# A change to a kernel

A Trainium2 kernel in raw Bass. Each change is traced through the code before it is run; then its result is given, and at the end why.

## The inputs

From the reference program:

~~~python
D_MODEL = 1024
BATCH = 1
SEQ = 256
DEPTH = 1
N_MEM = 256
ATTN_GROUPS = ((128, 1), (512, 4), (2048, 16))
N_GROUPS = len(ATTN_GROUPS)
ATTN_HEADS = 8
HEAD_DIM = 64
ATTN_WIDTH = ATTN_HEADS * HEAD_DIM
Q_BLOCK = 128
CONV_WIDTH = D_MODEL
CONV_K = 3
ATTN_COLS = N_GROUPS * 3 * ATTN_WIDTH
IN_WIDTH = ATTN_COLS + 3 * CONV_WIDTH
N_BRANCHES = 2
MEM_HEADS = 4
MEM_HEAD_DIM = 128
MEM_WIDTH = MEM_HEADS * MEM_HEAD_DIM
N_EXPERTS = 32
TOP_K = 4
D_FF = D_MODEL
SWIGLU_LIMIT = 7.0
SWIGLU_ALPHA = 1.702
MOE_BLOCK = 128
EPS = 1e-6
NEG_INF = -1e30
kernel_name = "hybrid_dilated_attn_shortconv_moe"
_drawn_inputs = setup_inputs
def setup_inputs(seed: int = 0) -> dict:
    key = jax.random.key(seed)
    ks = jax.random.split(key, 26)
    nrm = lambda k, shape, fan_in: jax.random.normal(k, shape, jnp.float32) * (fan_in ** -0.5)
    gain = lambda k, shape: 1.0 + 0.02 * jax.random.normal(k, shape, jnp.float32)
    small = lambda k, shape: 0.01 * jax.random.normal(k, shape, jnp.float32)
    L, D, E = DEPTH, D_MODEL, N_EXPERTS
    return {
        "x": jax.random.normal(ks[0], (BATCH, SEQ, D), jnp.float32),
        "mem": jax.random.normal(ks[1], (BATCH, N_MEM, D), jnp.float32),
        "norm_mix": gain(ks[2], (L, D)),
        "w_in": nrm(ks[3], (L, D, IN_WIDTH), D),
        "conv_w": nrm(ks[4], (L, CONV_K, CONV_WIDTH), CONV_K),
        "w_branch_attn": nrm(ks[5], (L, ATTN_WIDTH, D), ATTN_WIDTH),
        "w_branch_conv": nrm(ks[6], (L, CONV_WIDTH, D), CONV_WIDTH),
        "w_gate": nrm(ks[7], (L, D, N_BRANCHES * D), D),
        "b_gate": small(ks[8], (L, N_BRANCHES * D)),
        "w_out": nrm(ks[9], (L, D, D), D),
        "norm_cross": gain(ks[10], (L, D)),
        "norm_mem": gain(ks[11], (L, D)),
        "w_cq": nrm(ks[12], (L, D, MEM_WIDTH), D),
        "w_ckv": nrm(ks[13], (L, D, 2 * MEM_WIDTH), D),
        "w_co": nrm(ks[14], (L, MEM_WIDTH, D), MEM_WIDTH),
        "norm_moe": gain(ks[15], (L, D)),
        "router_w": nrm(ks[16], (L, D, E), D),
        "router_b": small(ks[17], (L, E)),
        "w_exp_gate": nrm(ks[18], (L, E, D, D_FF), D),
        "b_exp_gate": small(ks[19], (L, E, D_FF)),
        "w_exp_up": nrm(ks[20], (L, E, D, D_FF), D),
        "b_exp_up": small(ks[21], (L, E, D_FF)),
        "w_exp_down": nrm(ks[22], (L, E, D_FF, D), D_FF),
        "b_exp_down": small(ks[23], (L, E, D)),
        "norm_final": gain(ks[24], (D,)),
    }
def setup_inputs(seed=0):
    import zlib
    import numpy as np
    out = dict(_drawn_inputs(seed))
    spreads = {}
    factors = {'b_gate': 3.524,
     'norm_cross': 8.0,
     'norm_mem': 3.294,
     'b_exp_gate': 37.405,
     'b_exp_up': 53.427,
     'b_exp_down': 34.773,
     'norm_final': 8.13,
     'norm_moe': 4.132,
     'router_b': 5.78}
    for name, (base, spread) in spreads.items():
        noise = np.random.default_rng([zlib.crc32(name.encode()), seed]).standard_normal(out[name].shape)
        drawn = base * np.exp(spread * noise) if base else spread * noise
        out[name] = jnp.asarray(drawn.astype(out[name].dtype))
    for name, factor in factors.items():
        out[name] = (out[name] * factor).astype(out[name].dtype)
    return out
~~~

## The kernel

This version passes the check below. Parts that the changes do not touch are left out, as marked.

~~~python
from contextlib import ExitStack
import numpy as np
import concourse.bass as bass
from concourse import mybir
F32 = mybir.dt.float32
F32R = mybir.dt.float32r
I32 = mybir.dt.int32
ALU = mybir.AluOpType
ACT = mybir.ActivationFunctionType
AX_X = mybir.AxisListType.X
P = 128
T, D = 256, 1024
TT = T // P
DC = D // P
GROUPS, HEADS, HD = 3, 8, 64
AW = HEADS * HD
DILATION = (1, 4, 16)
WINDOW_STEPS = 128
PAIRS = HEADS // 2
CONV_K = 3
MH, MHD = 4, 128
E, TOPK, FF = 32, 4, 1024
SLOTS = 64
LIMIT, ALPHA, EPS = 7.0, 1.702, 1e-6
SENTINEL, TAKEN = -3.0e38, -3.3e38
MASKED = 1e30
KEYS1, KEYS0 = GROUPS * T, GROUPS * P
SCORES = KEYS1 + KEYS0
BLOCKS = SCORES // P
C_IDENT = 0
C_DIST = C_IDENT + P
C_BEFORE = C_DIST + SCORES
C_ONES = C_BEFORE + P
C_SLOT = C_ONES + P
C_PICK = C_SLOT + 2 * SLOTS
C_SLOPE = C_PICK + 3 * SLOTS
C_ALL = C_SLOPE + HEADS
V_MEM, V_MIX, V_CROSS = 0, DC, 2 * DC
V_BGATE = 3 * DC
V_CONV = V_BGATE + 2 * DC
V_ALL = V_CONV + CONV_K * DC
def constants():
# ... lines 43 to 53 left out
    c[:, C_SLOT:C_SLOT + 2 * SLOTS] = np.tile(np.arange(SLOTS), 2)[None, :]
# ... lines 55 to 58 left out
def build(nc, io):
    ctx = ExitStack()
    with ctx:
        def sb(name, shape, dt=F32):
            return ctx.enter_context(nc.sbuf_tensor(name, shape, dt))
        def sem(name):
            return ctx.enter_context(nc.semaphore(name))
        SLOT_N = DC * 512
        ring = sb("ring", [P, 6 * SLOT_N])
        ring_at = nc.sbuf_base - 6 * SLOT_N * 4
        def slot(s):
            return ring[:, s * SLOT_N:(s + 1) * SLOT_N]
        const = sb("const", [P, C_ALL])
        ident = const[:, C_IDENT:C_IDENT + P]
        h = sb("h", [P, TT, D])
        xT = sb("xT", [P, DC, T])
# ... lines 75 to 86 left out
        small = sb("small", [P, 64])
        wr = sb("wr", [P, DC, E])
        rb = sb("rb", [P, E])
        g_moe = sb("g_moe", [P, DC])
        rounds_i = sb("rounds_i", [P, 1], I32)
        mem_in = v[:, :, :, :].rearrange("p g a n -> p (g a n)")[:, 0:TT * D].rearrange("p (a d) -> p a d", a=TT)
        normed = qk[:, 1, :, :, :].rearrange("p g a t -> p (g a t)")[:, 0:TT * D].rearrange("p (a d) -> p a d", a=TT)
        vec_rows = prob[0:V_ALL, 0:P]
        PIECE_N = DC * 256
        land = [ring[:, n * PIECE_N:(n + 1) * PIECE_N].rearrange("p (c n) -> p c n", c=DC) for n in range(6)]
# ... lines 97 to 104 left out
        gc_sb = sb("gc_sb", [P, 2, T])
        conv_z = sb("conv_z", [P, 2, T + CONV_K - 1])
        flat_q = qk[:, 0, :, :, :].rearrange("p g a t -> p (g a t)")
        mixT = flat_q[:, 0:DC * T].rearrange("p (c t) -> p c t", c=DC)
# ... lines 109 to 122 left out
        chosen = flat_pt[:, 128:128 + TT * E].rearrange("p (a e) -> p a e", a=TT)
        gate_w = flat_pt[:, 256:256 + TT * E].rearrange("p (a e) -> p a e", a=TT)
        place = sb("place", [P, TT, E + 2])
        f = 0
        def region(n):
            nonlocal f
            f += n
            assert f <= 2 * DC * T
            return flat_g[:, f - n:f]
# ... lines 132 to 141 left out
        bias = [ycT[:, 4 * u:4 * u + 4, :].rearrange("p c t -> p (c t)") for u in range(2)]
        b_down = kmT[0:E, :, :].rearrange("p m t -> p (m t)")
        gate_wT = vm[0:E, 0, 0:TT * P].rearrange("p (a t) -> p a t", a=TT)
        outp = qk[:, 0, :, :, :].rearrange("p g a t -> p (g a t)")[:, 0:TT * D].rearrange("p (a d) -> p a d", a=TT)
        g_fin = flat_v[:, 2 * MH * T:2 * MH * T + D]
        ps = ctx.enter_context(nc.psum_tensor("ps", [P, 8 * 512], F32))
        def bank(b, lo=0, n=512):
            return ps[:, b * 512 + lo:b * 512 + lo + n]
# ... lines 150 to 158 left out
        rounds_f = small[:, 61:64]
        s_ident, s_const, s_vec, s_x, s_mem, s_wr, s_bd, s_gfin = (sem(n) for n in (
            "ident_loaded", "const_loaded", "vec_loaded", "x_loaded", "mem_loaded", "router_loaded", "down_bias_loaded", "final_gain_loaded"))
        s_ckv = [sem(f"ckv_loaded{n}") for n in range(2)]
        s_in = [sem(f"w_in_loaded{n}") for n in range(6)]
        s_piece = [sem(f"piece_loaded{n}") for n in range(5)]
        s_hi, s_lo = sem("hi_parts_ready"), sem("lo_parts_ready")
        s_xhi, s_xlo = sem("x_hi_ready"), sem("x_lo_ready")
        s_branch = sem("w_branch_loaded")
# ... lines 168 to 187 left out
        s_cs, s_cm, s_ce, s_cn, s_ct, s_cpt, s_cv, s_co_t = (sem(n) for n in (
            "cross_scores", "cross_max", "cross_exp", "cross_prob", "cross_turned", "cross_probT",
            "cross_out", "cross_outT"))
        s_seed, s_w, s_wT = sem("sum_seeded"), sem("token_weights_ready"), sem("token_weights_turned")
        s_lg, s_top, s_ex, s_sel, s_pos, s_route = (sem(n) for n in (
            "logits_ready", "top_ready", "top_exp_ready", "chosen_ready", "positions_ready", "routes_ready"))
# ... lines 194 to 202 left out
        FREE = 1
        UNITS_A = 6 * GROUPS
        UNITS_B = UNITS_A + 5 * PAIRS
        UNITS_M = UNITS_B + 4
        COPIED_B = 2 + UNITS_A + 4 * PAIRS
        PART_SLOT = (1, 2, 3, 4, 5, 0)
        w_in = io["w_in"].rearrange("(c p) n -> p c n", p=P)
        w_gate = io["w_gate"].rearrange("(c p) n -> p c n", p=P)
        w_in_q = io["w_in"].rearrange("(c p) (q n) -> q p c n", p=P, n=256)
        w_gate_q = io["w_gate"].rearrange("(c p) (q n) -> q p c n", p=P, n=256)
        CONV0 = GROUPS * 3 * AW
        def cols(s, n=512):
            return slot(s)[:, 0:DC * n].rearrange("p (c n) -> p c n", c=DC)
        def rows(s):
            return slot(s).rearrange("p (c n) -> p c n", c=4)
        block = ctx.enter_context(nc.Block())
        def load_expert(sp, e, before=None):
            wg = io["w_exp_gate"][bass.ds(e, 1)].rearrange("e (p c) n -> p (e c) n", c=DC)
            wu = io["w_exp_up"][bass.ds(e, 1)].rearrange("e (p c) n -> p (e c) n", c=DC)
            wd = io["w_exp_down"][bass.ds(e, 1)].rearrange("e (b p j) n -> p b (e j) n", b=2, j=4)
            parts = [wg[:, 0:4, :], wg[:, 4:8, :], wu[:, 0:4, :], wu[:, 4:8, :], wd[:, 0, :, :], wd[:, 1, :, :]]
            if before is None:
                free = ((s_unit, 2 + UNITS_B + 2), (s_unit, 2 + UNITS_M), (s_hp, 2), (s_hp, 4), (s_unit, 2 + UNITS_M + 2), (s_hp, 4 + 2 * TT))
            else:
                free = ((s_half, 3 * before - 2), (s_gate, before), (s_half, 3 * before - 1), (s_up, before),
                        (s_half, 3 * before), (s_y, before))
            for k in range(6):
                sp.wait_ge(*free[k])
                sp.dma_start(rows(PART_SLOT[k]), parts[k]).then_inc(s_slot[k], 16)
        @block.sync
        def _(sp):
            sp.dma_start(h[:, :, :], io["x"].rearrange("(a p) d -> p a d", p=P)).then_inc(s_x, 16)
            for n in range(6):
                sp.dma_start(land[n], w_in_q[n]).then_inc(s_in[n], 16)
            sp.dma_start(const[:, P:], io["const"][:, P:]).then_inc(s_const, 16)
            with sp.Fori(0, GROUPS - 1) as g:
                for n in range(6):
                    sp.wait_ge(s_lo, 2 * (6 * g + n) + 2)
                    sp.dma_start(land[n], w_in_q[bass.ds(6 * g + 6 + n, 1)].rearrange("q p c n -> p (q c) n"))\
                        .then_inc(s_in[n], 16)
            def load_pieces(i, cut_before):
                for n in range(5):
                    src = w_in_q[bass.ds(CONV0 // 256 + 4 * n + i, 1)] if n < 3 else \
                        w_gate_q[bass.ds(4 * (n - 3) + i, 1)]
                    sp.wait_ge(s_lo, cut_before(n))
                    sp.dma_start(land[n], src.rearrange("q p c n -> p (q c) n")).then_inc(s_piece[n], 16)
            load_pieces(0, lambda n: 2 * (6 * GROUPS - 6 + n) + 2)
            with sp.Fori(0, PAIRS - 1) as i:
                load_pieces(i + 1, lambda n: 2 * (6 * GROUPS + 5 * i + n) + 2)
            sp.wait_ge(s_lo, 2 * UNITS_B)
            sp.dma_start(rows(0), io["w_branch_attn"].rearrange("(c p) n -> p c n", p=P)).then_inc(s_branch, 16)
            for n in range(2):
                sp.dma_start(rows(1 + n), io["w_branch_conv"].rearrange("(b c p) n -> b p c n", b=2, p=P)[n])\
                    .then_inc(s_branch, 16)
            sp.wait_ge(s_unit, 2 + UNITS_B)
            sp.dma_start(mem_in, io["mem"].rearrange("(a p) d -> p a d", p=P)).then_inc(s_mem, 16)
            for n in range(2):
                sp.dma_start(cols(3 + n), io["w_out"].rearrange("(c p) n -> p c n", p=P)[:, :, n * 512:(n + 1) * 512])\
                    .then_inc(s_wout[n], 16)
            sp.wait_ge(s_conv, FREE + PAIRS)
            sp.dma_start(cols(5), io["w_cq"].rearrange("(c p) n -> p c n", p=P)).then_inc(s_cq, 16)
            sp.wait_ge(s_mixp, DC)
            for n in range(2):
                sp.dma_start(cols(1 + n), io["w_ckv"].rearrange("(c p) n -> p c n", p=P)[:, :, n * 512:(n + 1) * 512])\
                    .then_inc(s_ckv[n], 16)
            sp.dma_start(rows(0), io["w_co"].rearrange("(c p) n -> p c n", p=P)).then_inc(s_co, 16)
            load_expert(sp, 0)
            with sp.Fori(1, E) as e:
                load_expert(sp, e, e)
            sp.wait_ge(s_rounds, 1)
            rounds = sp.value_load(rounds_i[0:1, 0:1], min_val=1, max_val=T // SLOTS)
            with sp.If(rounds > 1):
                with sp.Fori(1, rounds) as r:
                    with sp.Fori(0, E) as e:
                        load_expert(sp, e, E * r + e)
            for tt in range(TT):
                sp.wait_ge(s_out, tt + 1)
                sp.dma_start(io["out"][tt * P:(tt + 1) * P, :], outp[:, tt, :]).then_inc(s_store, 16)
            sp.wait_ge(s_store, 16 * TT)
        @block.gpsimd
        def _(pool):
            nc.gpsimd.memset(stage_q, 0.0).then_inc(s_zero, 1)
            nc.gpsimd.memset(conv_z[:, :, 0:CONV_K - 1], 0.0).then_inc(s_zero, 1)
            nc.gpsimd.memset(logit[:, :, E:E + 4], SENTINEL).then_inc(s_zero, 1)
            nc.gpsimd.memset(wanted[:, :, 4:8], SENTINEL).then_inc(s_zero, 1)
            nc.gpsimd.memset(place[:, :, E:E + 2], -1.0).then_inc(s_zero, 1)
            pool.wait_ge(s_zero, 5)
            pool.wait_ge(s_evac, 2 + UNITS_A)
            with pool.Fori(0, PAIRS) as i:
                for u in range(2):
                    rs = slice(u * HD, (u + 1) * HD)
                    pool.wait_ge(s_score, 2 * i + u + 1)
                    nc.gpsimd.tensor_copy(stage_q[rs, u, :, :], qk[rs, 0, :, bass.ds(i, 1), :]).then_inc(s_stage, 1)
                    pool.wait_ge(s_stage, 2 * i + u + 1)
            pool.wait_ge(s_unit, 2 + UNITS_M)
            for u in range(2):
                nc.gpsimd.memset(bias[u], 0.0).then_inc(s_zero, 1)
            pool.wait_ge(s_zero, 7)
            def load_bias(u, e):
                for k, name in enumerate(("b_exp_gate", "b_exp_up")):
                    pool.dma_start(bias[u][k:k + 1, :], io[name][bass.ds(e, 1), :]).then_inc(s_bias[u], 16)
            for u in range(2):
                load_bias(u, u)
            with pool.Fori(1, E // 2) as i:
                for u in range(2):
                    pool.wait_ge(s_up, 2 * i + u - 1)
                    load_bias(u, 2 * i + u)
            pool.wait_ge(s_rounds, 1)
            rounds = pool.value_load(rounds_i[0:1, 0:1], min_val=1, max_val=T // SLOTS)
            with pool.If(rounds > 1):
                with pool.Fori(1, rounds) as r:
                    with pool.Fori(0, E // 2) as i:
                        for u in range(2):
                            pool.wait_ge(s_up, E * r + 2 * i + u - 1)
                            load_bias(u, 2 * i + u)
        @block.tensor
        def _(pe):
            def turn_vectors():
                pe.wait_ge(s_ident, 16)
                pe.wait_ge(s_vec, 16 * 5)
                nc.tensor.transpose(bank(2, 0, V_ALL), vec_rows, ident[0:V_ALL, 0:V_ALL]).then_inc(s_vecT, 1)
            def turn_normed(k):
                for tt in range(TT):
                    pe.wait_ge(s_nrm, TT * k + tt + 1)
                    for c in range(DC):
                        last = nc.tensor.transpose(bank(4 + 2 * tt, c * P, P), normed[:, tt, c * P:(c + 1) * P], ident)
                    last.then_inc(s_trn, 1)
            def project_T(b, w, c0, src):
                for j in range(2):
                    for c in range(DC):
                        last = nc.tensor.matmul(bank(b, j * T, T), w[:, c, c0 + j * P:c0 + (j + 1) * P], src[:, c, :],
                                                start=(c == 0), stop=(c == DC - 1))
                return last
            def project(b, w, tt, src):
                for c in range(DC):
                    last = nc.tensor.matmul(bank(b), src[:, c, tt * P:(tt + 1) * P], w[:, c, :],
                                            start=(c == 0), stop=(c == DC - 1))
                return last
# ... lines 341 to 345 left out
            PARTS = ((0, 0), (0, 1), (1, 0))
            def project_cut(b, k, transposed, cut_before):
                for j in range(2):
                    for half in range(2):
                        if j == 0:
                            pe.wait_ge(s_lo, cut_before + half + 1)
                        for c in range(4 * half, 4 * half + 4):
                            for wp, xp in PARTS:
                                w, x = cut[:, k, wp, c, :], x_part[xp][:, c, :]
                                s_, m_ = (w[:, j * P:(j + 1) * P], x) if transposed else (x[:, j * P:(j + 1) * P], w)
                                last = nc.tensor.matmul(bank(b, j * T, T), s_, m_, start=(c == 0 and wp + xp == 0),
                                                        stop=(c == DC - 1 and wp == 1))
                return last
# ... lines 359 to 364 left out
            def scores(i, u):
                pe.wait_ge(s_stage, 2 * i + u + 1)
                pe.wait_ge(s_scread, FREE + 2 * i + u)
                for g in range(GROUPS):
                    nc.tensor.matmul(ps[:, 2 * 512 + g * T:2 * 512 + (g + 1) * T], stage_q[:, u, g, P:T],
                                     qk[:, 1, g, bass.ds(i, 1), :], start=True, stop=True)
                for g in range(GROUPS):
                    last = nc.tensor.matmul(bank(4, g * P, P), stage_q[:, u, g, 0:P],
                                            qk[:, 1, g, bass.ds(i, 1), 0:P], start=True, stop=True)
                last.then_inc(s_score, 1)
            def turn_probs(i, u):
                pe.wait_ge(s_prob, 2 * (2 * i + u) + 2)
                pe.wait_ge(s_ya, FREE + 2 * i + u)
                for b in range(BLOCKS):
                    last = nc.tensor.transpose(bank(5, b * P, P), prob[:, b * P:(b + 1) * P], ident)
                last.then_inc(s_ptp, 1)
            def attend(i, u):
                pe.wait_ge(s_pt, 2 * i + u + 1)
                for tt, (b0, kts) in enumerate(((2 * GROUPS, 1), (0, 2))):
                    for g in range(GROUPS):
                        for kt in range(kts):
                            last = nc.tensor.matmul(
                                bank(7, 256 + tt * HD, HD), probT[:, b0 + g * kts + kt, :],
                                v[:, g, kt, bass.ds(2 * HD * i + u * HD, HD)],
                                start=(g == 0 and kt == 0), stop=(g == GROUPS - 1 and kt == kts - 1))
                last.then_inc(s_pv, 1)
            def unit(i, n, k):
                if n == 4:
                    pe.wait_ge(s_xc, i + 1)
                elif n == 3:
                    pe.wait_ge(s_evac, 2 + UNITS_A + 4 * i + 2)
                else:
                    pe.wait_ge(s_evac, 2 + UNITS_A + 4 * i - 1 + n)
                project_cut(k, k, True, 2 * (UNITS_A + 5 * i + n)).then_inc(s_unit, 1)
            with pe.Fori(0, PAIRS // 2) as ii:
                for q in range(2):
# ... lines 401 to 413 left out
            for j in range(4):
                for tt in range(TT):
                    last = nc.tensor.transpose(bank(2, j * T + tt * P, P), ya[:, tt, j * P:(j + 1) * P], ident)
            last.then_inc(s_yat, 1)
            pe.wait_ge(s_branch, 16 * 3)
# ... lines 419 to 455 left out
            for tt in range(TT):
                for m in range(MH):
                    last = nc.tensor.matmul(bank(2 + 2 * tt, m * T, T), qcT[:, m, tt * P:(tt + 1) * P], kmT[:, m, :],
                                            start=True, stop=True)
                last.then_inc(s_cs, 1)
            for tt in range(TT):
                pe.wait_ge(s_cn, tt + 1)
                for m in range(MH):
                    for b in range(TT):
                        last = nc.tensor.transpose(bank((6, 2)[tt], (m * TT + b) * P, P),
                                                   pc[:, tt, m, b * P:(b + 1) * P], ident)
                last.then_inc(s_ct, 1)
                pe.wait_ge(s_cpt, tt + 1)
# ... lines 469 to 478 left out
                        last = nc.tensor.matmul(bank(4 + 2 * tt + half), ocT[:, tt, m, :],
                                                rows(0)[:, m, half * 512:(half + 1) * 512],
                                                start=(m == 0), stop=(m == MH - 1))
                    last.then_inc(s_hp, 1)
            pe.wait_ge(s_h, 2 * 2 * TT)
            for tt in range(TT):
                for half in range(2):
                    last = nc.tensor.matmul(bank(2 * tt + half), ident, h[:, tt, half * 512:(half + 1) * 512],
                                            start=True, stop=False, skip_group_check=True)
            turn_normed(3)
            pe.wait_ge(s_xT, 4 * TT)
            pe.wait_ge(s_wr, 48)
            for tt in range(TT):
                for c in range(DC):
                    last = nc.tensor.matmul(bank(6, tt * E, E), xT[:, c, tt * P:(tt + 1) * P], wr[:, c, :],
                                            start=(c == 0), stop=(c == DC - 1))
            last.then_inc(s_lg, 1)
            pe.wait_ge(s_sel, TT)
            before, ones = const[:, C_BEFORE:C_BEFORE + P], const[:, C_ONES:C_ONES + P]
            nc.tensor.matmul(bank(7, 0, E), before, chosen[:, 0, :], start=True, stop=True)
            nc.tensor.matmul(bank(7, E, E), ones, chosen[:, 0, :], start=True, stop=False)
            nc.tensor.matmul(bank(7, E, E), before, chosen[:, 1, :], start=False, stop=True)
            nc.tensor.matmul(bank(7, 2 * E, E), ones, chosen[:, 0, :], start=True, stop=False)
            nc.tensor.matmul(bank(7, 2 * E, E), ones, chosen[:, 1, :], start=False, stop=True).then_inc(s_pos, 1)
            def gather(count):
                pe.wait_ge(s_pick, 2 * count)
                for c in range(DC):
                    for tt in range(TT):
                        last = nc.tensor.matmul(bank(6, c * SLOTS, SLOTS), normed[:, tt, c * P:(c + 1) * P],
                                                pick[:, tt, :], start=(tt == 0), stop=(tt == TT - 1))
                last.then_inc(s_gat, 1)
            def wide(b, k0, u, w0, row, count):
                for half in range(2 if row is not None else 0):
                    nc.tensor.matmul(bank(b)[half * SLOTS:(half + 1) * SLOTS, :],
                                     const[:, C_PICK + row * SLOTS:C_PICK + (row + 1) * SLOTS],
                                     bias[u][:, half * 512:(half + 1) * 512], start=True, stop=False)
                for part in range(2):
                    pe.wait_ge(s_slot[k0 + part], 16 * count)
                    for j in range(4):
                        for half in range(2):
                            last = nc.tensor.matmul(bank(b)[half * SLOTS:(half + 1) * SLOTS, :],
                                                    w0(part, j), rows(PART_SLOT[k0 + part])[:, j, half * 512:(half + 1) * 512],
                                                    start=(row is None and part == 0 and j == 0),
                                                    stop=(part == 1 and j == 3))
                    if part == 0:
                        last.then_inc(s_half, 1)
                return last
            def expert_body(u, count, pairs, gathers):
                pe.wait_ge(s_xg, gathers)
                pe.wait_ge(s_bias[u], 32 * pairs)
                wide(4, 0, u, lambda part, j: xg[:, 4 * part + j, :], 0, count).then_inc(s_gate, 1)
                wide(5, 2, u, lambda part, j: xg[:, 4 * part + j, :], 1, count).then_inc(s_up, 1)
                pe.wait_ge(s_spr, 2 * count)
                for tt in range(TT):
                    last = nc.tensor.transpose(bank(7, tt * P, P), spread[:, tt, :], ident)
                last.then_inc(s_sprt, 1)
                gather(gathers + 1)
                pe.wait_ge(s_hdn, count)
                pe.wait_ge(s_xg, gathers + 1)
                for j in range(4):
                    last = nc.tensor.transpose(bank(6, j * P, P),
                                               hdn.rearrange("p (n j) -> p j n", j=4)[:, j, :], ident)
                last.then_inc(s_ht, 1)
                pe.wait_ge(s_hT, count)
                pe.wait_ge(s_sprT, count)
                wide(7, 4, u, lambda part, j: hdnT[:, j, part * SLOTS:(part + 1) * SLOTS], None, count).then_inc(s_y, 1)
                pe.wait_ge(s_ysb, count)
                for tt in range(TT):
                    for half in range(2):
                        rs = slice(half * SLOTS, (half + 1) * SLOTS)
                        last = nc.tensor.matmul(bank(2 * tt + half), spreadT[rs, tt, :], y_sb[rs, :],
                                                start=False, stop=False, skip_group_check=True)
                last.then_inc(s_sum, 1)
            gather(1)
            pe.wait_ge(s_bd, 16)
            pe.wait_ge(s_w, 1)
            for tt in range(TT):
                last = nc.tensor.transpose(bank(7, 128 + tt * P, P)[0:E, :], gate_w[:, tt, :], ident)
            last.then_inc(s_seed, 1)
            pe.wait_ge(s_wT, 1)
            for tt in range(TT):
                for half in range(2):
                    last = nc.tensor.matmul(bank(2 * tt + half), gate_wT[:, tt, :],
                                            b_down[:, half * 512:(half + 1) * 512],
                                            start=False, stop=False, skip_group_check=True)
            last.then_inc(s_seed, 1)
            with pe.Fori(0, E // 2) as i:
                for u in range(2):
                    expert_body(u, 2 * i + u + 1, i + 1, 2 * i + u + 1)
            pe.wait_ge(s_rounds, 1)
            rounds = pe.value_load(rounds_i[0:1, 0:1], min_val=1, max_val=T // SLOTS)
            with pe.If(rounds > 1):
                with pe.Fori(1, rounds) as r:
                    gather((E + 1) * r + 1)
                    with pe.Fori(0, E // 2) as i:
                        for u in range(2):
                            expert_body(u, E * r + 2 * i + u + 1, E // 2 * r + i + 1, (E + 1) * r + 2 * i + u + 1)
        @block.scalar
        def _(act):
            act.nop().then_inc(s_evac, 2)
            act.dma_start(ident, io["const"][:, 0:P]).then_inc(s_ident, 16)
            for row, name, n in ((V_MEM, "norm_mem", DC), (V_MIX, "norm_mix", DC), (V_CROSS, "norm_cross", DC),
                                 (V_BGATE, "b_gate", 2 * DC), (V_CONV, "conv_w", CONV_K * DC)):
                act.dma_start(vec_rows[row:row + n, :], io[name].rearrange("(a n) -> a n", n=P)).then_inc(s_vec, 16)
            act.dma_start(wr[:, :, :], io["router_w"].rearrange("(p c) e -> p c e", c=DC)).then_inc(s_wr, 16)
            act.dma_start(rb[:, :], io["router_b"].rearrange("(a e) -> a e", a=1).to_broadcast([P, E])).then_inc(s_wr, 16)
            act.dma_start(g_moe[:, :], io["norm_moe"].rearrange("(p c) -> p c", c=DC)).then_inc(s_wr, 16)
            def sumsq_std(k, src):
                for tt in range(TT):
                    nc.scalar.activation(normed[:, tt, :], src(tt), ACT.Square,
                                         accum_out=sumsq[:, tt:tt + 1]).then_inc(s_sq, 1)
                act.wait_ge(s_var, k + 1)
                nc.scalar.activation(std, var, ACT.Sqrt).then_inc(s_std, 1)
            def copy_unit(n, dst, src):
                act.wait_ge(s_unit, 2 + n)
                nc.scalar.copy(dst, src).then_inc(s_evac, 1)
            two = "p (a t) -> p a t"
            def evac_a(g, n):
                act.wait_ge(s_unit, 2 + 6 * g + n + 1)
                if n < 4:
                    dst = qk[:, n // 2, bass.ds(g, 1), 2 * (n % 2):2 * (n % 2) + 2, :]
                    src = bank(n % 2).rearrange("p (g a t) -> p g a t", g=1, a=2)
                else:
                    dst = v[:, bass.ds(g, 1), :, (n - 4) * 256:(n - 3) * 256]
                    src = bank(n % 2).rearrange("p (g a n) -> p g a n", g=1, a=2)
                nc.scalar.copy(dst, src).then_inc(s_evac, 1)
            act.wait_ge(s_x, 16)
            sumsq_std(0, lambda tt: h[:, tt, :])
            for tt in range(TT):
                act.wait_ge(s_xT, tt + 1)
                nc.scalar.copy(xT_hi[:, :, tt * P:(tt + 1) * P], x_whole[:, :, tt * P:(tt + 1) * P]).then_inc(s_xhi, 1)
            def high(k, src):
                for half in range(2):
                    cs = slice(4 * half, 4 * half + 4)
                    nc.scalar.copy(cut[:, k, 0, cs, :], src[:, cs, :]).then_inc(s_hi, 1)
            with act.Fori(0, GROUPS) as g:
                for n in range(6):
# ... lines 616 to 621 left out
            def exps(i, u):
                act.wait_ge(s_nmax, 2 * i + u + 1)
                for tt, cs in ((0, slice(KEYS1, SCORES)), (1, slice(0, KEYS1))):
                    nc.scalar.activation(prob[:, cs], prob[:, cs], ACT.Exp, bias=nmax[:, u, tt:tt + 1],
                                         scale=HD ** -0.5, accum_out=psum_[:, u, tt:tt + 1]).then_inc(s_prob, 1)
            def copy_probs(i, u):
                act.wait_ge(s_ptp, 2 * i + u + 1)
                nc.scalar.copy(probT[:, :, :], ps[:, 5 * 512:5 * 512 + SCORES].rearrange("p (b q) -> p b q", q=P))\
                    .then_inc(s_pt, 1)
            def high_b(i, n, k):
                act.wait_ge(s_piece[n], 16 * i + 16)
                act.wait_ge(s_unit, 2 + UNITS_A + 5 * i + n - 1)
                high(k, land[n])
            def gate(i, b, k):
                act.wait_ge(s_unit, 2 + UNITS_A + 5 * i + 4 + b)
                for j in range(2):
                    ins = nc.scalar.activation(gates[:, b, bass.ds(2 * i + j, 1), :],
                                               bank(k, j * T, T).rearrange("p (a t) -> p a t", a=1),
                                               ACT.Sigmoid, bias=vecs[:, bass.ds(V_BGATE + b * DC + j + 2 * i, 1)])
                ins.then_inc(s_evac, 1)
            with act.Fori(0, PAIRS // 2) as ii:
# ... lines 643 to 658 left out
            act.wait_ge(s_yat, 1)
            nc.scalar.copy(yaT, ps[:, 2 * 512:4 * 512].rearrange("p (j t) -> p j t", j=4)).then_inc(s_yaT, 1)
            act.wait_ge(s_mem, 16)
            sumsq_std(1, lambda tt: mem_in[:, tt, :])
# ... lines 663 to 665 left out
            for j in range(2):
                copy_unit(UNITS_B + 1 + j, kmT[:, 2 * j:2 * j + 2, :], bank(j).rearrange(two, a=2))
            for tt in range(TT):
                copy_unit(UNITS_B + 3 + tt, vm[:, tt, :], bank(tt))
            for j in range(2):
                copy_unit(UNITS_M + 1 + j, qcT[:, 2 * j:2 * j + 2, :], bank(j).rearrange(two, a=2))
            for tt in range(TT):
                act.wait_ge(s_cm, tt + 1)
                for m in range(MH):
                    nc.scalar.activation(pc[:, tt, m, :], bank(2 + 2 * tt, m * T, T), ACT.Exp,
                                         bias=cneg[:, tt, m:m + 1], scale=MHD ** -0.5,
                                         accum_out=csum[:, tt, m:m + 1]).then_inc(s_ce, 1)
            for tt in range(TT):
                act.wait_ge(s_ct, tt + 1)
                nc.scalar.copy(pcT[:, tt, :, :, :], bank((6, 2)[tt], 0, 1024)
                               .rearrange("p (m b t) -> p m b t", m=MH, b=TT)).then_inc(s_cpt, 1)
                act.wait_ge(s_cv, tt + 1)
                nc.scalar.copy(ocT[:, tt, :, :], bank(tt).rearrange("p (m t) -> p m t", m=MH)).then_inc(s_co_t, 1)
            act.wait_ge(s_h, 4 * TT)
            sumsq_std(3, lambda tt: h[:, tt, :])
            act.dma_start(g_fin, io["norm_final"].rearrange("(a d) -> a d", a=1).to_broadcast([P, D])).then_inc(s_gfin, 16)
            act.dma_start(b_down, io["b_exp_down"]).then_inc(s_bd, 16)
            act.wait_ge(s_top, 1)
            for tt in range(TT):
                nc.scalar.activation(gate_w[:, tt, :], logit[:, tt, 0:E], ACT.Exp,
                                     bias=topneg[:, tt:tt + 1]).then_inc(s_ex, 1)
            act.wait_ge(s_seed, 1)
            nc.scalar.copy(gate_wT, bank(7, 128, TT * P)[0:E, :].rearrange("p (a t) -> p a t", a=TT)).then_inc(s_wT, 1)
            def expert_body(count):
                act.wait_ge(s_g, count)
                nc.scalar.activation(act_s, act_g, ACT.Sigmoid, scale=ALPHA).then_inc(s_sig, 1)
                act.wait_ge(s_sprt, FREE + count)
                nc.scalar.copy(spreadT, bank(7, 0, TT * P).rearrange("p (a t) -> p a t", a=TT)).then_inc(s_sprT, 1)
                act.wait_ge(s_ht, count)
                nc.scalar.copy(hdnT, bank(6).rearrange("p (j s) -> p j s", j=4)).then_inc(s_hT, 1)
                act.wait_ge(s_y, count)
                nc.scalar.copy(y_sb, bank(7)).then_inc(s_ysb, 1)
            with act.Fori(0, E // 2) as i:
                for u in range(2):
                    expert_body(2 * i + u + 1)
            act.wait_ge(s_sum, E)
            act.wait_ge(s_rounds, 1)
            rounds = act.value_load(rounds_i[0:1, 0:1], min_val=1, max_val=T // SLOTS)
            with act.If(rounds > 1):
                with act.Fori(1, rounds) as r:
                    with act.Fori(0, E // 2) as i:
                        for u in range(2):
                            expert_body(E * r + 2 * i + u + 1)
                    act.wait_ge(s_sum, E * r + E)
            sumsq_std(4, lambda tt: bank(2 * tt, 0, D))
        @block.vector
        def _(dve):
            steps = [0]
            def link(ins):
                steps[0] += 1
                ins.then_inc(s_dve, 1)
                dve.wait_ge(s_dve, steps[0])
            def norm(k, src, permuted=False):
                dve.wait_ge(s_sq, TT * (k + 1))
                nc.vector.tensor_scalar(var, sumsq, 1.0 / D, EPS, ALU.mult, ALU.add).then_inc(s_var, 1)
                dve.wait_ge(s_std, k + 1)
                link(nc.vector.reciprocal(rstd, std))
                for tt in range(TT):
                    dst, x = normed[:, tt, :], src(tt)
                    if permuted:
                        dst = dst.rearrange("t (c p) -> t c p", c=DC)
                        x = x.rearrange("t (p c) -> t c p", c=DC)
                    nc.vector.tensor_scalar(dst, x, rstd[:, tt:tt + 1], None, ALU.mult).then_inc(s_nrm, 1)
            def gained(k, dst, gain):
                for tt in range(TT):
                    dve.wait_ge(s_trn, TT * k + tt + 1)
                    nc.vector.tensor_tensor(dst[:, :, tt * P:(tt + 1) * P],
                                            bank(4 + 2 * tt, 0, D).rearrange("p (c t) -> p c t", c=DC),
                                            gain.rearrange("p (c o) -> p c o", o=1).to_broadcast([P, DC, P]),
                                            ALU.mult).then_inc(s_xT, 1)
            dve.nop().then_inc(s_scread, FREE)
# ... lines 742 to 745 left out
            norm(0, lambda tt: h[:, tt, :])
            gained(0, x_whole, vecs[:, V_MIX:V_MIX + DC])
            for tt in range(TT):
                ts = slice(tt * P, (tt + 1) * P)
# ... lines 750 to 752 left out
            def low(k, src, m):
                for half in range(2):
                    cs = slice(4 * half, 4 * half + 4)
                    dve.wait_ge(s_hi, 2 * m + half + 1)
                    nc.vector.tensor_tensor(cut[:, k, 1, cs, :], src[:, cs, :], cut[:, k, 0, cs, :].bitcast(F32),
                                            ALU.subtract).then_inc(s_lo, 1)
            with dve.Fori(0, GROUPS) as g:
                for n in range(6):
                    low(n % 2, land[n], 6 * g + n)
            def soft(i, u, n):
                dve.wait_ge(s_score, 2 + 2 * i + u + 1)
                slope = const[:, bass.ds(C_SLOPE + u + 2 * i, 1)]
                for cs, b in ((slice(0, KEYS1), 2), (slice(KEYS1, SCORES), 4)):
                    ins = nc.vector.scalar_tensor_tensor(
                        out=prob[:, cs], in0=const[:, C_DIST + cs.start:C_DIST + cs.stop], scalar=slope,
                        in1=bank(b, 0, cs.stop - cs.start), op0=ALU.mult, op1=ALU.add)
                ins.then_inc(s_scread, 1)
# ... lines 770 to 774 left out
            def take_out(i, u, n):
                dve.wait_ge(s_prob, 2 * (2 * i + u) + 2)
                n(nc.vector.reciprocal(rinv[:, u, :], psum_[:, u, :]))
                dve.wait_ge(s_pv, 2 * i + u + 1)
                for tt in range(TT):
                    ins = nc.vector.tensor_scalar(ya[:, tt, bass.ds(2 * HD * i + u * HD, HD)],
                                                  bank(7, 256 + tt * HD, HD), rinv[:, u, tt:tt + 1], None, ALU.mult)
                ins.then_inc(s_ya, 1)
# ... lines 783 to 785 left out
            with dve.Fori(0, PAIRS // 2) as ii:
                for q in range(2):
                    i = 2 * ii + q
                    k = [0]
                    def n(ins):
                        k[0] += 1
                        ins.then_inc(s_dve, 1)
                        dve.wait_ge(s_dve, base + per * i + k[0])
# ... lines 794 to 801 left out
                    dve.wait_ge(s_evac, 2 + UNITS_A + 4 * i + 2)
                    nc.vector.tensor_tensor(conv_z[:, :, CONV_K - 1:], bank(q).rearrange("p (a t) -> p a t", a=2),
                                            gc_sb[:, :, :], ALU.mult).then_inc(s_xc, 1)
                    low(q, land[4], UNITS_A + 5 * i + 4)
                    dve.wait_ge(s_xc, i + 1)
                    for tap in range(CONV_K):
                        for j in range(2):
                            w = vecs[:, bass.ds(V_CONV + tap * DC + j + 2 * i, 1)]
                            z = conv_z[:, j:j + 1, tap:tap + T]
                            y = ycT[:, bass.ds(2 * i + j, 1), :]
# ... lines 812 to 822 left out
            for m in range(DC):
# ... lines 824 to 830 left out
                if m == 3:
                    norm(1, lambda tt: mem_in[:, tt, :])
            gained(1, memT, vecs[:, V_MEM:V_MEM + DC])
            for half in range(2):
                for tt in range(TT):
# ... lines 836 to 839 left out
            norm(2, lambda tt: h[:, tt, :])
            gained(2, xT, vecs[:, V_CROSS:V_CROSS + DC])
            for tt in range(TT):
                dve.wait_ge(s_cs, tt + 1)
# ... lines 844 to 846 left out
            for tt in range(TT):
                dve.wait_ge(s_ce, MH * (tt + 1))
                link(nc.vector.reciprocal(cinv[:, tt, :], csum[:, tt, :]))
                nc.vector.tensor_tensor(pc[:, tt, :, :], pc[:, tt, :, :],
                                        cinv[:, tt, :].rearrange("p (m o) -> p m o", o=1).to_broadcast([P, MH, T]),
                                        ALU.mult).then_inc(s_cn, 1)
            for tt in range(TT):
# ... lines 854 to 857 left out
            dve.wait_ge(s_h, 4 * TT)
            norm(3, lambda tt: h[:, tt, :], permuted=True)
            dve.wait_ge(s_wr, 48)
            gained(3, xT, g_moe[:, :])
            dve.wait_ge(s_lg, 1)
            for tt in range(TT):
                ins = nc.vector.tensor_tensor(logit[:, tt, 0:E], bank(6, tt * E, E), rb[:, :], ALU.add)
            link(ins)
            for tt in range(TT):
# ... lines 867 to 878 left out
            dve.wait_ge(s_ex, TT)
            link(nc.vector.tensor_tensor(gate_w[:, :, :], gate_w[:, :, :], chosen[:, :, :], ALU.mult))
            link(nc.vector.tensor_reduce(topsum, gate_w[:, :, :], AX_X, ALU.add))
            link(nc.vector.reciprocal(topinv, topsum))
            for tt in range(TT):
                ins = nc.vector.tensor_scalar(gate_w[:, tt, :], gate_w[:, tt, :], topinv[:, tt:tt + 1], None, ALU.mult)
            ins.then_inc(s_w, 1)
            dve.wait_ge(s_w, 1)
            dve.wait_ge(s_pos, 1)
            for tt in range(TT):
# ... lines 889 to 897 left out
            nc.vector.tensor_copy(rounds_i[:, :], rounds_f[:, 2:3]).then_inc(s_rounds, 1)
            slots1, slots2 = const[:, C_SLOT:C_SLOT + SLOTS], const[:, C_SLOT:C_SLOT + 2 * SLOTS]
            def picks(e):
                for tt in range(TT):
                    nc.vector.tensor_scalar(pick[:, tt, :], slots1, place[:, tt, bass.ds(e, 1)], None, ALU.is_equal)\
                        .then_inc(s_pick, 1)
            def spreads(e):
                for tt in range(TT):
                    nc.vector.tensor_scalar(spread[:, tt, :], slots2, place[:, tt, bass.ds(e, 1)],
                                            gate_w[:, tt, bass.ds(e, 1)], ALU.is_equal, ALU.mult).then_inc(s_spr, 1)
            def take_gathered(gathers):
                dve.wait_ge(s_gat, gathers)
                nc.vector.tensor_tensor(xg[:, :, :], bank(6).rearrange("p (c s) -> p c s", c=DC),
                                        g_moe[:, :].rearrange("p (c o) -> p c o", o=1).to_broadcast([P, DC, SLOTS]),
                                        ALU.mult).then_inc(s_xg, 1)
            def expert_body(e, count, gathers):
                picks(e + 1)
                dve.wait_ge(s_sprt, count)
                spreads(e)
                dve.wait_ge(s_gate, count)
                nc.vector.tensor_scalar(act_g, bank(4), LIMIT, None, ALU.min).then_inc(s_g, 1)
                dve.wait_ge(s_sig, count)
                nc.vector.tensor_tensor(act_s, act_g, act_s, ALU.mult)
                dve.wait_ge(s_up, count)
                ins = nc.vector.tensor_scalar(act_l, bank(5), -LIMIT, LIMIT, ALU.max, ALU.min)
                ins.then_inc(s_lin, 1)
                dve.wait_ge(s_lin, count)
                nc.vector.scalar_tensor_tensor(out=hdn, in0=act_l, scalar=1.0, in1=act_s, op0=ALU.add, op1=ALU.mult)\
                    .then_inc(s_hdn, 1)
                take_gathered(gathers + 1)
# ... lines 928 to 952 left out
_IN = ("x", "mem", "norm_mix", "w_in", "conv_w", "w_branch_attn", "w_branch_conv", "w_gate", "b_gate", "w_out",
       "norm_cross", "norm_mem", "w_cq", "w_ckv", "w_co", "norm_moe", "router_w", "router_b",
       "w_exp_gate", "b_exp_gate", "w_exp_up", "b_exp_up", "w_exp_down", "b_exp_down", "norm_final")
def kernel(**inputs):
    import concourse.bacc as bacc
    from concourse.bass_utils import run_bass_kernel_spmd
    nc = bacc.Bacc("TRN2", target_bir_lowering=False, num_devices=1)
    arrays, io = {}, {}
    for name in _IN:
        a = np.ascontiguousarray(inputs[name])
        if name != "norm_final":
            a = a.reshape(a.shape[1:])
        if name == "conv_w":
            a = a.reshape(-1)
        arrays[f"in_{name}"] = a
    arrays["in_const"] = constants()
    for key, a in arrays.items():
        io[key[3:]] = nc.dram_tensor(key, a.shape, F32, kind="ExternalInput").ap()
    io["out"] = nc.dram_tensor("out_h", (T, D), F32, kind="ExternalOutput").ap()
    build(nc, io)
    r = run_bass_kernel_spmd(nc, [arrays], core_ids=[0])
    return r.results[0]["out_h"].reshape(inputs["x"].shape)
~~~

## The check

Each version is built for the chip and then run in the instruction-level simulator with its race detector on. The run must end, and the outputs must be finite and agree with the reference within bounds. A version can fail by a data race, a semaphore race, a deadlock, NaN or inf, wrong values, a read of memory that it has not written, or a refusal by the build. The simulator fills memory that was never written with NaN and refuses most reads of bytes that still belong to an earlier tile.

## Change 1, to the kernel above

~~~diff
--- before.py
+++ after.py
@@ -232,9 +232,16 @@
         @block.sync
         def _(sp):
             sp.dma_start(h[:, :, :], io["x"].rearrange("(a p) d -> p a d", p=P)).then_inc(s_x, 16)
+            sp.dma_start(ident, io["const"][:, 0:P]).then_inc(s_ident, 16)
+            for row, name, n in ((V_MEM, "norm_mem", DC), (V_MIX, "norm_mix", DC), (V_CROSS, "norm_cross", DC),
+                                 (V_BGATE, "b_gate", 2 * DC), (V_CONV, "conv_w", CONV_K * DC)):
+                sp.dma_start(vec_rows[row:row + n, :], io[name].rearrange("(a n) -> a n", n=P)).then_inc(s_vec, 16)
             for n in range(6):
                 sp.dma_start(land[n], w_in_q[n]).then_inc(s_in[n], 16)
             sp.dma_start(const[:, P:], io["const"][:, P:]).then_inc(s_const, 16)
+            sp.dma_start(wr[:, :, :], io["router_w"].rearrange("(p c) e -> p c e", c=DC)).then_inc(s_wr, 16)
+            sp.dma_start(rb[:, :], io["router_b"].rearrange("(a e) -> a e", a=1).to_broadcast([P, E])).then_inc(s_wr, 16)
+            sp.dma_start(g_moe[:, :], io["norm_moe"].rearrange("(p c) -> p c", c=DC)).then_inc(s_wr, 16)
             with sp.Fori(0, GROUPS - 1) as g:
                 for n in range(6):
                     sp.wait_ge(s_lo, 2 * (6 * g + n) + 2)
@@ -249,9 +256,10 @@
             load_pieces(0, lambda n: 2 * (6 * GROUPS - 6 + n) + 2)
             with sp.Fori(0, PAIRS - 1) as i:
                 load_pieces(i + 1, lambda n: 2 * (6 * GROUPS + 5 * i + n) + 2)
-            sp.wait_ge(s_lo, 2 * UNITS_B)
+            sp.wait_ge(s_lo, 2 * UNITS_B - 6)
             sp.dma_start(rows(0), io["w_branch_attn"].rearrange("(c p) n -> p c n", p=P)).then_inc(s_branch, 16)
             for n in range(2):
+                sp.wait_ge(s_lo, 2 * UNITS_B - 2 + 2 * n)
                 sp.dma_start(rows(1 + n), io["w_branch_conv"].rearrange("(b c p) n -> b p c n", b=2, p=P)[n])\
                     .then_inc(s_branch, 16)
             sp.wait_ge(s_unit, 2 + UNITS_B)
@@ -500,6 +508,18 @@
             nc.tensor.matmul(bank(7, E, E), before, chosen[:, 1, :], start=False, stop=True)
             nc.tensor.matmul(bank(7, 2 * E, E), ones, chosen[:, 0, :], start=True, stop=False)
             nc.tensor.matmul(bank(7, 2 * E, E), ones, chosen[:, 1, :], start=False, stop=True).then_inc(s_pos, 1)
+            pe.wait_ge(s_bd, 16)
+            pe.wait_ge(s_w, 1)
+            for tt in range(TT):
+                last = nc.tensor.transpose(bank(4, tt * P, P)[0:E, :], gate_w[:, tt, :], ident)
+            last.then_inc(s_seed, 1)
+            pe.wait_ge(s_wT, 1)
+            for tt in range(TT):
+                for half in range(2):
+                    last = nc.tensor.matmul(bank(2 * tt + half), gate_wT[:, tt, :],
+                                            b_down[:, half * 512:(half + 1) * 512],
+                                            start=False, stop=False, skip_group_check=True)
+            last.then_inc(s_seed, 1)
             def gather(count):
                 pe.wait_ge(s_pick, 2 * count)
                 for c in range(DC):
@@ -550,18 +570,6 @@
                                                 start=False, stop=False, skip_group_check=True)
                 last.then_inc(s_sum, 1)
             gather(1)
-            pe.wait_ge(s_bd, 16)
-            pe.wait_ge(s_w, 1)
-            for tt in range(TT):
-                last = nc.tensor.transpose(bank(7, 128 + tt * P, P)[0:E, :], gate_w[:, tt, :], ident)
-            last.then_inc(s_seed, 1)
-            pe.wait_ge(s_wT, 1)
-            for tt in range(TT):
-                for half in range(2):
-                    last = nc.tensor.matmul(bank(2 * tt + half), gate_wT[:, tt, :],
-                                            b_down[:, half * 512:(half + 1) * 512],
-                                            start=False, stop=False, skip_group_check=True)
-            last.then_inc(s_seed, 1)
             with pe.Fori(0, E // 2) as i:
                 for u in range(2):
                     expert_body(u, 2 * i + u + 1, i + 1, 2 * i + u + 1)
@@ -576,13 +584,6 @@
         @block.scalar
         def _(act):
             act.nop().then_inc(s_evac, 2)
-            act.dma_start(ident, io["const"][:, 0:P]).then_inc(s_ident, 16)
-            for row, name, n in ((V_MEM, "norm_mem", DC), (V_MIX, "norm_mix", DC), (V_CROSS, "norm_cross", DC),
-                                 (V_BGATE, "b_gate", 2 * DC), (V_CONV, "conv_w", CONV_K * DC)):
-                act.dma_start(vec_rows[row:row + n, :], io[name].rearrange("(a n) -> a n", n=P)).then_inc(s_vec, 16)
-            act.dma_start(wr[:, :, :], io["router_w"].rearrange("(p c) e -> p c e", c=DC)).then_inc(s_wr, 16)
-            act.dma_start(rb[:, :], io["router_b"].rearrange("(a e) -> a e", a=1).to_broadcast([P, E])).then_inc(s_wr, 16)
-            act.dma_start(g_moe[:, :], io["norm_moe"].rearrange("(p c) -> p c", c=DC)).then_inc(s_wr, 16)
             def sumsq_std(k, src):
                 for tt in range(TT):
                     nc.scalar.activation(normed[:, tt, :], src(tt), ACT.Square,
@@ -690,7 +691,7 @@
                 nc.scalar.activation(gate_w[:, tt, :], logit[:, tt, 0:E], ACT.Exp,
                                      bias=topneg[:, tt:tt + 1]).then_inc(s_ex, 1)
             act.wait_ge(s_seed, 1)
-            nc.scalar.copy(gate_wT, bank(7, 128, TT * P)[0:E, :].rearrange("p (a t) -> p a t", a=TT)).then_inc(s_wT, 1)
+            nc.scalar.copy(gate_wT, bank(4, 0, TT * P)[0:E, :].rearrange("p (a t) -> p a t", a=TT)).then_inc(s_wT, 1)
             def expert_body(count):
                 act.wait_ge(s_g, count)
                 nc.scalar.activation(act_s, act_g, ACT.Sigmoid, scale=ALPHA).then_inc(s_sig, 1)
~~~

### Trace

1. The hunks in order.
   - Sync queue start: the loads of `ident`, the five `vec_rows` pieces, `wr`, `rb` and `g_moe` are added, on `s_ident`, `s_vec`, `s_wr`.
   - Sync queue, branch weights: one wait of `2 * UNITS_B` on `s_lo` becomes `2 * UNITS_B - 6`, then `2 * UNITS_B - 2 + 2 * n` per block. Ring slots 0, 1, 2.
   - Tensor queue: the seeding block (`s_bd`, `s_w`, `s_seed`, `s_wT`, banks 0 to 3) moves from after `gather(1)` to right after the `s_pos` matmul. Its transposes go to bank 4, columns 0 to 255, instead of bank 7, columns 128 to 383.
   - Scalar queue: the nine start loads are removed, and the `gate_wT` copy reads bank 4.

2. Start loads. Each old load appears once on the sync queue, so the totals are `s_ident` 16, `s_vec` 80, `s_wr` 48. The printed waits are `pe.wait_ge(s_ident, 16)`, `pe.wait_ge(s_vec, 16 * 5)`, `pe.wait_ge(s_wr, 48)` and `dve.wait_ge(s_wr, 48)`. Could a partial count satisfy one of them? The Trainium skill (DMA: Bandwidth & Descriptors) states that DMAs sharing a semaphore can fill an intermediate count from different transfers. Every one of these waits asks for the full total, which no subset reaches, so completion order among them does not matter. No wait precedes these loads on the sync queue, so none can be held back.

3. Destinations of the moved loads. `V_CONV` = 24 + 16 = 40 and `V_ALL` = 64, so `vec_rows` is `prob[0:64, 0:128]`, with rows 0-7, 8-15, 16-23, 24-39 and 40-63 written once each. `const[:, P:]` is disjoint from `ident`. `wr`, `rb` and `g_moe` are allocations of their own. Is a plain fp32 copy legal here? There is no cast, accumulate or transpose, and `to_broadcast` repeats only the source. Both sync and scalar queues are hardware-generated queues by the same skill page, so the move asks for no new capability. The first reuse of `prob` is `soft`, whose printed wait is on `s_score`; scores need projections made from `x_whole`, which is scaled by `vecs`. The evacuation of `vecs` is in a left-out part, but the reader `turn_vectors` keeps its full waits.

4. Waits lost from the scalar queue. The removed lines held only DMA issues and increments, with no wait. `act.nop().then_inc(s_evac, 2)` remains, and the next printed act wait is `s_x` 16, still incremented by the first sync DMA. Nothing on act depended on having issued them.

5. Branch weights: geometry. `SLOT_N` = 4096 words and `PIECE_N` = 2048 words. Slot 0 covers `land[0]`, `land[1]`; slot 1 covers `land[2]`, `land[3]`; slot 2 covers `land[4]`, `land[5]`. `UNITS_A` = 18, `UNITS_B` = 38. `low(k, src, m)` adds two to `s_lo` per unit, so unit m is finished at 2m + 2.
   - First pair, i = 0: units 18 to 22, finished at 38, 40, 42, 44, 46.
   - Middle pair, i = 2: units 28 to 32, finished at 58 to 66; the last piece load waits for 66.
   - Last pair, i = 3: units 33 to 37, finished at 68, 70, 72, 74, 76.

6. Does each write follow its readers?
   - `rows(0)` now waits for 70: `land[0]` was finished at 68, `land[1]` at 70.
   - `rows(1)` waits for 76 - 2 = 74: `land[2]` at 72, `land[3]` at 74.
   - `rows(2)` waits for 76: `land[4]` at 76. `land[5]` is filled only in the first phase, units up to 17, finished by 36.

   The other reader of a piece is `high` on the scalar engine. `low` waits `s_hi, 2 * m + half + 1` before it increments, so each `s_lo` count implies that the scalar copy of the same half has completed. Is the unit order on the vector queue ascending? The printed `low(q, land[4], UNITS_A + 5 * i + 4)` and its `s_hi` thresholds are consistent with it. Pieces 0 to 3 of `low` sit in lines left out, and are not guessed at beyond the fact that the retained waits `2 * (6 * GROUPS + 5 * i + n) + 2` rely on that same meaning.

7. Could another buffer share slots 0 or 1 between counts 70 and 76? `cut` and the x parts are laid out in left-out lines. But each earlier pair overwrites `land[0]` to `land[3]` on the per-piece counts, so a longer-lived tenant there would be overwritten in every trip. The only half-slot not rewritten per pair is `land[5]`, and its slot keeps the old threshold of 76. The printed reader of the branch weights waits for `s_branch` 48, all three transfers, so starting one sooner exposes no partial read.

8. Seeding: can it block? PE increments `s_pos` first, then waits `s_bd` 16 and `s_w` 1. `s_bd` comes from act's `b_down` DMA, issued before `act.wait_ge(s_top, 1)`. `s_w` comes from the vector queue after `s_ex`, and is incremented before `dve.wait_ge(s_pos, 1)`. Act passes `s_top`, computes the exps, then waits `s_seed` 1, which the transposes give; its copy gives `s_wT` 1. The vector engine's `picks` can proceed meanwhile. Then `gather(1)` waits for `s_pick` 2. None of these waits on PE depends on a later PE instruction, so there is no cycle. The `s_seed` wait for 1 can be met only by the transposes, because the second increment needs `s_wT`.

9. Bank 4 before the transposes. Its previous contents come from `turn_normed(3)`, tt = 0, spanning banks 4 and 5; the reader is `gained(3, ...)` on the vector engine. PE passed `pe.wait_ge(s_xT, 4 * TT)` before the router matmuls, so that read is complete. Earlier output-projection readers precede `pe.wait_ge(s_h, 2 * 2 * TT)`. Bank 5 is not touched.

10. Bank 4 after the transposes. Act reads `bank(4, 0, TT * P)[0:E, :]`, matching 32 partitions by 256 columns. The next PE write to bank 4 is `wide(4, ...)` in the first expert body, after `pe.wait_ge(s_wT, 1)`, so act's read has finished. Are stale written-bits left? The bias matmuls in `wide` use `start=True` for both 64-partition halves, which clears them by the Trainium skill's PSUM page. While act reads bank 4, PE is stopped at `s_wT` and the vector engine reads positions in bank 7. The PSUM page makes collisions per bank and quadrant, and these banks differ.

11. Accumulators. Banks 0 to 3 were opened by `ident` times `h` with `start=True, stop=False`. The four seed matmuls use `start=False` over the same full bank widths, so they add. Nothing between clears those banks: the `turn_normed(3)` transposes go to banks 4 to 7, logits to bank 6, positions to bank 7, the seed transposes to bank 4. Running the seed before `gather(1)` only reorders disjoint banks.

12. SBUF operands of the seed. `gate_w` is final at `s_w` 1, since all `topinv` scalings precede it on the vector queue, and the printed later uses are reads. `gate_wT` reuses `vm`, whose cross-attention matmuls lie earlier on PE. `b_down` reuses `kmT`, loaded after `s_h` 8 and covered by `s_bd`. Left-out lines hold the position arithmetic; whether they use scratch elsewhere does not alter these reads as printed.

13. Later trips. For count 2 and count 32, `wide(4, ...)` follows the usual `s_xg` chain; `gather(count + 1)` and the spread transposes are unchanged. The extra rounds contain no seed, so `s_seed` ends at 2 as before.

14. Weighing. The riskiest new access is the transpose of `gate_w` into bank 4, between `gained(3)` and the first expert. It is closed in front by `pe.wait_ge(s_xT, 4 * TT)` and behind by `pe.wait_ge(s_wT, 1)`. The early write of slot 0 is closed by count 70. The residual doubt lies in left-out lines. The forecast is a pass.

Verdict before the run: it passes the check (chance of passing: 93 in 100).

### Result

The version passed the check.

## Why change 1 passed

A near version failed with a data race:

~~~text
PsumBankConflict: PSUM bank conflict (core 0): DVE READ(ps) and the earlier PE WRITE(ps) both use PSUM bank 7, partitions 0-31, and nothing orders them: the earlier instruction is PE instruction #2380 and engine DVE is only synchronized with PE instructions through #2378.
Prior Instruction I-2237 :  PE Matmult out=[dt.float32@ps_set+3840:[[4096, 32], [1, 128]]] in=[dt.float32@const_set:[[1864, 128], [1, 128]], dt.float32@probT_set+288:[[1152, 128], [1, 32]]] start_tensor_calc=True stop_tensor_calc=True is_transpose=True tile_size=(128, 32) tile_position=(0, 0)  update:S[sum_seeded]++1
[cut]
~~~

From that version to this one:

~~~diff
--- before.py
+++ after.py
@@ -512,5 +512,5 @@
             pe.wait_ge(s_w, 1)
             for tt in range(TT):
-                last = nc.tensor.transpose(bank(7, 128 + tt * P, P)[0:E, :], gate_w[:, tt, :], ident)
+                last = nc.tensor.transpose(bank(4, tt * P, P)[0:E, :], gate_w[:, tt, :], ident)
             last.then_inc(s_seed, 1)
             pe.wait_ge(s_wT, 1)
@@ -692,5 +692,5 @@
                                      bias=topneg[:, tt:tt + 1]).then_inc(s_ex, 1)
             act.wait_ge(s_seed, 1)
-            nc.scalar.copy(gate_wT, bank(7, 128, TT * P)[0:E, :].rearrange("p (a t) -> p a t", a=TT)).then_inc(s_wT, 1)
+            nc.scalar.copy(gate_wT, bank(4, 0, TT * P)[0:E, :].rearrange("p (a t) -> p a t", a=TT)).then_inc(s_wT, 1)
             def expert_body(count):
                 act.wait_ge(s_g, count)
~~~

The most fragile place is the seeding block, now directly after the matmul that increments `s_pos`. That increment lets the vector engine start reading the positions in bank 7. Earlier the block stood after `gather(1)`, whose `pe.wait_ge(s_pick, 2 * count)` asks for two picks. The vector engine makes them only after its position arithmetic, so that wait kept the bank 7 transposes behind those reads.

The near version moved the block but kept `bank(7, 128 + tt * P, P)[0:E, :]`. Its message names a PE write at offset 3840 = 7 * 512 + 256, which is the tt = 1 transpose, with the update on `sum_seeded`. The vector engine was synchronized only through PE #2378, likely the `s_pos` matmul, and the write is #2380. The positions fill columns 0 to 95 and the transposes 128 to 383. Disjoint columns do not help: by the message and the Trainium skill's PSUM page, two engines collide per bank and quadrant.

`bank(4, tt * P, P)` removes the shared bank. Bank 4 is free in front, because `pe.wait_ge(s_xT, 4 * TT)` follows the last vector read of it. It is free behind, because `pe.wait_ge(s_wT, 1)` holds PE until the scalar copy has read it. The earlier branch-weight loads are held by `s_lo` at 70, 74 and 76.

The trace in hindsight. The forecast was right. Steps 9 to 11 decided it: bank 4 is drained before the transposes and read before its next write, while the positions stay in bank 7. The trace did not say that the move gives up the `s_pick` wait of `gather(1)`, which makes the choice of bank decisive; it only noted that "these banks differ". Steps 3, 6, 7 and 12 leaned partly on left-out lines (`vecs` evacuation, `low` for pieces 0 to 3, the layout of `cut`, position scratch). The pass settles these for the simulator run only; a chip run is not run.

To carry over. When a PE block that writes PSUM is moved ahead of a wait, check whether that wait also kept another engine's reads of the same bank and quadrant apart, even where the columns are disjoint.
